# A change to a kernel

A Trainium2 kernel in raw Bass. Each change is traced through the code before it is run; then its result is given, and at the end why.

## The inputs

From the reference program:

~~~python
D_MODEL = 1024
BATCH = 1
SEQ = 2048
DEPTH = 1
DEC_BATCH = 8
DEC_SEQ = 16
PAST_LEN = 1024
CHUNK = 64
HG_HEADS = 4
HG_DK = 128
HG_DV = 128
HG_WIDTH = HG_HEADS * HG_DV
RW_HEADS = 8
RW_HEAD = 64
RW_WIDTH = RW_HEADS * RW_HEAD
MIX_WIDTH = HG_WIDTH + RW_WIDTH
HG_PROJ = 2 * HG_HEADS * HG_DK + 2 * HG_WIDTH
RW_PROJ = 3 * RW_WIDTH
IN_WIDTH = HG_PROJ + RW_PROJ
RW_DECAY_LORA = 64
RW_ICLR_LORA = 64
RW_VRES_LORA = 32
RW_GATE_LORA = 128
N_GROUPS = 4
EXPERTS_PER_GROUP = 8
N_EXPERTS = N_GROUPS * EXPERTS_PER_GROUP
TOP_K = 2
D_EXPERT = 512
MOE_BLOCK = 128
NORM_EPS = 1e-6
RW_GN_EPS = 64e-5
kernel_name = 'hybrid_hgrn2_rwkv7_hmoe_stream_step'
~~~

The reference program's inputs, by name, type and shape:

~~~text
x_prompt: float32 [1, 2048, 1024]
x_sample: float32 [8, 16, 1024]
state_hgrn: float32 [1, 8, 4, 128, 128]
state_rwkv: float32 [1, 8, 8, 64, 64]
state_shift: float32 [1, 8, 1024]
c_prompt: float32 [1, 1024]
c_sample: float32 [8, 1024]
w_ada: float32 [1, 1024, 6144]
b_ada: float32 [1, 6144]
norm_mix_w: float32 [1, 1024]
norm_ffn_w: float32 [1, 1024]
w_in: float32 [1, 1024, 3584]
w_out: float32 [1, 1024, 1024]
hg_lb_logits: float32 [1, 512]
hg_norm_w: float32 [1, 512]
rw_mu_proj: float32 [1, 1536]
rw_mu_lora: float32 [1, 3, 1024]
rw_w0: float32 [1, 512]
rw_w1: float32 [1, 1024, 64]
rw_w2: float32 [1, 64, 512]
rw_a0: float32 [1, 512]
rw_a1: float32 [1, 1024, 64]
rw_a2: float32 [1, 64, 512]
rw_g1: float32 [1, 1024, 128]
rw_g2: float32 [1, 128, 512]
rw_mu_vres: float32 [0, 1024]
rw_v0: float32 [0, 512]
rw_v1: float32 [0, 1024, 32]
rw_v2: float32 [0, 32, 512]
rw_kk: float32 [1, 512]
rw_ka: float32 [1, 512]
rw_rk: float32 [1, 8, 64]
rw_ln_w: float32 [1, 512]
rw_ln_b: float32 [1, 512]
router_g_w: float32 [1, 1024, 4]
router_g_b: float32 [1, 4]
router_e_w: float32 [1, 4, 1024, 8]
router_e_b: float32 [1, 4, 8]
w_gate: float32 [1, 32, 1024, 512]
w_up: float32 [1, 32, 1024, 512]
w_down: float32 [1, 32, 512, 1024]
final_norm_w: float32 [1024]
~~~

## The kernel

This version passes the check below. Parts that the changes do not touch are left out, as marked.

~~~python
# ... lines 1 to 3 stand in the diff
from concourse import mybir
from concourse.bass import ds
F32 = mybir.dt.float32
I32 = mybir.dt.int32
U32 = mybir.dt.uint32
ALU = mybir.AluOpType
ACT = mybir.ActivationFunctionType
AX = mybir.AxisListType
D = 1024
KD = D // 128
SEQ = 2048
NSEQ, DEC = 8, 16
T = SEQ + NSEQ * DEC
NT = T // 128
# ... lines 18 to 35 left out
N_RK, N_HK = 5, 10
# ... lines 37 to 47 left out
    return np.concatenate([x.astype(np.float32) for x in out + levels + levels_t], axis=1)
# ... lines 49 to 76 left out
def load_hk(eng, t, f, out, landed, parts=((0, N_HK),)):
# ... lines 78 to 81 left out
def project(nc, t, bonus, ends, normed, held, early):
    names = []
    with ExitStack() as ctx:
        def sb(name, shape, dt=F32):
            return ctx.enter_context(nc.sbuf_tensor("pj_" + name, shape, dt))
        sems = {}
        def ev(name):
            if name not in sems:
                sems[name] = sem_of(nc, names, "pj_" + name)
            return sems[name]
# ... lines 92 to 108 left out
        ident = held["ident"]
# ... lines 110 to 120 left out
        carry = sb("carry", [128, 3])
        stat = sb("stat", [128, 2, 4])
        one = sb("one", [128, 1])
        spare = rk[:, :, :].rearrange("p a b -> p (a b)").rearrange("p (a n) -> p a n", n=D)
# ... lines 125 to 201 left out
        def _(eng):
            eng.dma_start(ident[:, :], t["const"][:, 128 * C_ID:128 * C_ID + 128]).then_inc(ev("small_in"), 16)
# ... lines 204 to 271 left out
            for n, c, g in pairs():
# ... lines 273 to 275 left out
                rows = slice(N_RK * 128 * c, N_RK * 128 * (c + 1))
# ... lines 277 to 279 left out
                for s0, s1, ws in ((0, N_LEVELS, w), (N_LEVELS, N_HK, w)) if g < NG - 1 else ((0, low, w), (low, N_LEVELS, LAST), (N_LEVELS, N_HK, w)):
                    rows = slice((N_HK * c + s0) * 128, (N_HK * c + s1) * 128)
# ... lines 282 to 300 left out
        def _(eng):
# ... lines 302 to 411 left out
            for n, c, g in pairs():
# ... lines 413 to 423 left out
                if m is not None:
                    eng.wait_ge(ev("wt_in"), 32)
                    rows = hT_cols(m)
# ... lines 427 to 454 left out
        def _(eng):
# ... lines 456 to 527 left out
            for n, c, g in pairs():
                w, k0 = width(g), token(g)
                def scaled(out, bank, mu, name):
# ... lines 531 to 591 left out
        def _(eng):
            count = 0
            vstep = ev("vector_step")
            def step(ins):
                nonlocal count
                count += 1
                ins.then_inc(vstep, 1)
# ... lines 599 to 632 left out
            def keep_h(m):
# ... lines 634 to 639 left out
                for a in range(2):
                    dst = hT_cols(m)[:, 4 * a:4 * a + 4, :].rearrange("p k (s t) -> p k s t", s=NSEQ)
                    scale, shift = [mod_T[:, :, 32 * (2 * kind + a) + 1:32 * (2 * kind + a) + 9].unsqueeze(3).to_broadcast([128, 4, NSEQ, DEC]) for kind in (1, 0)]
# ... lines 643 to 691 left out
            def keep_bonus(n, c, g):
                eng.wait_ge(ev("bonus_made"), n + 1)
                for odd in range(2):
                    tiles = [ck // 2 for ck in chunks(g) if ck % 2 == odd]
                    q0, q1 = tiles[0] - chunks(g)[0] // 2, tiles[-1] + 1 - chunks(g)[0] // 2
                    rows = slice(64 * odd, 64 * odd + 64)
# ... lines 698 to 799 left out
def recur(nc, t, bonus, ends, normed, held, held_in, early):
    names = []
    names.extend(early.values())
    with ExitStack() as ctx:
        def sb(name, shape, dt=F32):
            return ctx.enter_context(nc.sbuf_tensor("re_" + name, shape, dt))
        sems = {}
        def ev(name):
            if name not in sems:
                sems[name] = sem_of(nc, names, "re_" + name)
            return sems[name]
# ... lines 811 to 814 left out
        rows = sb("rows", [128, 2, 512])
        ident = held["ident"][:, :]
# ... lines 817 to 951 left out
        def _(eng):
# ... lines 953 to 1028 left out
            def product(f, kind, banks, h, c):
                p, o = f % 2, 128 * (h // 2)
                rows = across(c) if kind == RK_B0 else chunk(c)
# ... lines 1032 to 1196 left out
            def quarter(g):
# ... lines 1198 to 1272 left out
            for pair in range(2):
                eng.wait_ge(ev("std_values"), 2)
                for n in range(2):
                    for h in range(8):
                        o = slice(256 * n + 64 * (h // 2), 256 * n + 64 * (h // 2) + 64)
                        for g in (2 * pair, 2 * pair + 1):
                            rows = quarter(g ^ 2)
# ... lines 1280 to 1288 left out
        def _(eng):
# ... lines 1290 to 1301 left out
            def keep_tok(f, n):
# ... lines 1303 to 1305 left out
                for c in range(2):
                    rows = across(c) if n == 1 else chunk(c)
# ... lines 1308 to 1387 left out
            eng.activation(rst[:, 2, :], rst[:, 2, :], ACT.Exp, scale=-0.5).then_inc(ev("y_root"), 1)
# ... lines 1389 to 1395 left out
        def _(eng):
            def finish_y(b):
                p = b % 2
                eng.wait_ge(ev("y_root"), b + 1)
                eng.tensor_tensor(heads(yc[:, :], 8), heads(yc[:, :], 8), rst[:, 2, :].unsqueeze(2).to_broadcast([128, 8, RW_N]), ALU.mult).then_inc(ev("y_step"), 1)
                eng.wait_ge(ev("y_step"), 3 * b + 1)
                eng.tensor_tensor(yc[:, :], yc[:, :], rows[:, 0, :], ALU.mult).then_inc(ev("y_step"), 1)
# ... lines 1403 to 1422 left out
            for n in range(2):
                cols = even[:, n, :]
                eng.tensor_tensor(qbd[n][:, :, :], qbb[p][:, :, :], cols.unsqueeze(1).to_broadcast([128, 4, 128]), ALU.mult).then_inc(ev("back_masked"), 1)
                eng.tensor_tensor(ard[n][:, :, :, :], rkf[TAIL % 3][:, :, RK_A0:RK_A1 + 1, :],
                                  cols.unsqueeze(1).unsqueeze(1).to_broadcast([128, 4, 2, 128]), ALU.mult).then_inc(ev("back_masked"), 1)
# ... lines 1428 to 1434 left out
        def _(eng):
            count = 0
            vstep = ev("vector_step")
            def step(ins):
                nonlocal count
                count += 1
                ins.then_inc(vstep, 1)
# ... lines 1442 to 1448 left out
            eng.sem_inc(ev("zeroed"), 1)
# ... lines 1450 to 1475 left out
            def mask_products(f, n):
# ... lines 1477 to 1481 left out
                for c in range(2):
                    rows = (across(c), chunk(c))[n // 2]
# ... lines 1484 to 1491 left out
            def mask_y(f, lv):
                eng.wait_ge(ev("y_made"), before(f, 5) + lv)
                for g in range(2):
                    src = P_C[:, 256 * g:256 * g + 256] if lv == 1 else (P_C, P_D)[g][:, 0:256]
                    eng.copy_predicated(every_other(Y[lv - 1], g), level_mask(C_LEVEL_T, lv).bitcast(U32).unsqueeze(1).to_broadcast([128, 4, CH]),
                                        heads(src, 4)).then_inc(ev("y_kept"), 1)
            def mask_score(f, n):
                eng.wait_ge(ev("score_made"), before(f, 7) + n + 1)
                src, out = heads(P_ST[:, 256:512], 4), att[f % 2][:, :, :]
                if n == 0:
                    eng.tensor_tensor(out, src, eye[:, :].unsqueeze(1).to_broadcast([128, 4, CH]), ALU.mult).then_inc(ev("scored"), 1)
                else:
                    eng.wait_ge(ev("scored"), before(f, 7) + n)
                    eng.copy_predicated(out, level_mask(C_LEVEL, n - 1).bitcast(U32).unsqueeze(1).to_broadcast([128, 4, CH]), src).then_inc(ev("scored"), 1)
            def keep_xtf(f):
                eng.wait_ge(ev("xtf_made"), f + 1)
                for g in range(2):
                    eng.tensor_tensor(every_other(XTF[f % 2], g), heads((P_A, P_B)[g][:, 256:512], 4),
                                      eye[:, :].unsqueeze(1).to_broadcast([128, 4, CH]), ALU.subtract).then_inc(ev("xtf_kept"), 1)
# ... lines 1511 to 1515 left out
            def o_scale(b):
# ... lines 1517 to 1520 left out
                eng.tensor_tensor(heads(mix[p][:, 0:512], 4), heads(P_O[:, :], 4), hst[:, 1, :].unsqueeze(2).to_broadcast([128, 4, 128]), ALU.mult).then_inc(ev("o_scaled"), 1)
# ... lines 1522 to 1525 left out
            def y_centre(b):
# ... lines 1527 to 1535 left out
                eng.tensor_tensor(by_parity(yc[:, :]), y8, mean.unsqueeze(3).to_broadcast([128, 2, 4, RW_N]), ALU.subtract).then_inc(ev("y_centred"), 1)
# ... lines 1537 to 1541 left out
            def y_bonus(b):
# ... lines 1543 to 1550 left out
                eng.tensor_tensor(vb[:, :], vb[:, :], rows[:, 1, :], ALU.add).then_inc(ev("bonus_ready"), 1)
# ... lines 1552 to 1631 left out
N_GROUPS, PER_GROUP = 4, 8
N_EXPERTS = N_GROUPS * PER_GROUP
TOP_K = 2
NR = N_GROUPS + N_EXPERTS
N_SMALL = 4 + N_GROUPS
D_EXPERT = 512
BLOCK = 32
# ... lines 1639 to 1645 stand in the diff
    for n in matrices:
        src = t[("w_gate", "w_up", "w_down")[n]][0, ds(e, 1)].rearrange("e (p k) n -> p (e k) n", p=128)
        eng.dma_start(gate_up[:, n, :, :] if n < 2 else down[:, :, :], src).then_inc(loaded[n], 16)
def merge(nc, t, expert, gates, wgu, wd, loaded, held, held_in, tables):
    names = []
    with ExitStack() as ctx:
        def sb(name, shape, dt=F32):
            return ctx.enter_context(nc.sbuf_tensor("merge_" + name, shape, dt))
        sems = {}
        def ev(name):
            if name not in sems:
                sems[name] = sem_of(nc, names, "merge_" + name)
            return sems[name]
        wr, wr_bias, ident, iota = [held[name] for name in ("wr", "wr_bias", "ident", "iota")]
        names.append(held_in)
        w = sb("w", [128, KD, D])
        maps = sb("maps", [128, 2, 3, D])
# ... lines 1663 to 1665 left out
        x1 = sb("x1", [128, 2, D])
        h2 = sb("h2", [128, 2, D])
# ... lines 1668 to 1675 left out
        pick = sb("pick", [128, N_GROUPS, PER_GROUP])
        es = sb("es", [128, PER_GROUP])
        ex = sb("ex", [128, 8])
        zeros = sb("zeros", [128, D])
# ... lines 1680 to 1685 left out
        def tiles(eng, body):
# ... lines 1687 to 1694 left out
        def _(eng):
            def at_tile(i, n):
                return n * 128 if i is None else i * 256 + n * 128
            def load_m(i, n):
                if n >= 2:
                    eng.wait_ge(ev("m_turned"), at(i, 2, n - 1))
                eng.dma_start(m_in[:, n % 2, :], t["mix"][ds(at_tile(i, n), 128), :]).then_inc(ev(f"m_in{n % 2}"), 16)
            def load_x(i, n):
                if i is None and n == NT - 1:
                    src = t["x_sample"].rearrange("b t d -> (b t) d")
                else:
                    src = t["x_prompt"][0, ds(at_tile(i, n), 128), :]
                eng.dma_start(x[:, n % 2, :], src).then_inc(ev(f"x_in{n % 2}"), 16)
            def body(i, n):
                p = n % 2
                eng.wait_ge(ev("x1_ready"), at(i, 2, n + 1))
                eng.dma_start(t["x1"][ds(at_tile(i, n), 128), :], x1[:, p, :]).then_inc(ev(f"x1_out{p}"), 16)
                if not (i is None and n + 3 > NT - 1):
                    load_m(i, n + 3)
# ... lines 1714 to 1724 stand in the diff
                            eng.dma_start(maps[DEC * s:DEC * s + DEC, 1, a, :],
                                          t["mods"][1 + s:2 + s, row * D:row * D + D].to_broadcast([DEC, D])).then_inc(ev("sample_maps_in"), 16)
                if i is None:
                    for e, matrix in {0: [(0, 0)], 1: [(0, 1)], NT - 3: [(0, 2), (1, 0)], NT - 2: [(1, 1)], NT - 1: [(1, 2)]}.get(n, []):
                        load_expert(eng, t, e, wgu[e], wd[e], loaded[e], [matrix])
            load_m(None, 0)
            load_m(None, 1)
            for half in range(2):
                for part in range(2):
                    k, c = slice(4 * part, 4 * part + 4), slice(512 * half, 512 * half + 512)
                    eng.dma_start(w[:, k, c], t["w_out"][0].rearrange("(k p) n -> p k n", p=128)[:, k, c]).then_inc(ev(f"w_in{half}{part}"), 16)
            load_x(None, 0)
            for n, row in enumerate((GATE1, SCALE2, SHIFT2)):
                eng.dma_start(maps[:, 0, n, :], t["mods"][0:1, row * D:row * D + D].to_broadcast([128, D])).then_inc(ev("maps_in"), 16)
            load_x(None, 1)
            load_m(None, 2)
            for n, c in enumerate((C_ID, C_CUM, C_ONES)):
                eng.dma_start(tables["const"][:, n, :], t["const"][:, 128 * c:128 * c + 128]).then_inc(ev("tables_in"), 16)
            eng.dma_start(tables["iota"][:, :], t["iota"]).then_inc(ev("tables_in"), 16)
# ... lines 1744 to 1750 stand in the diff
        @block.tensor
        def _(eng):
            def turn_m(i, n):
# ... lines 1754 to 1756 left out
                for k in range(KD):
                    ins = eng.transpose(PT0[:, k, :], m_in[:, n % 2, 128 * k:128 * k + 128], ident[:, :])
# ... lines 1759 to 1777 left out
            def logits(i, n):
# ... lines 1779 to 1783 left out
                for k in range(KD):
                    for c in range(2):
                        tokens = slice(64 * c, 64 * c + 64)
# ... lines 1787 to 1802 left out
        def _(eng):
# ... lines 1804 to 1819 left out
            def body(i, n):
# ... lines 1821 to 1825 left out
                if n >= 2:
                    eng.wait_ge(ev(f"h2_out{n % 2}"), at(i, 16, 16 * (n // 2)))
                    eng.wait_ge(ev("h2_turned"), at(i, 2, n - 1))
                eng.activation(h2[:, n % 2, :], x1[:, n % 2, :], ACT.Square, accum_out=stat[:, 0:1]).then_inc(ev("squared"), 1)
# ... lines 1830 to 1832 left out
                eng.activation(stat[:, 3:4], stat[:, 2:3], ACT.Exp, scale=-0.5).then_inc(ev("root_ready"), 1)
# ... lines 1834 to 1842 left out
        def _(eng):
            count = 0
            vstep = ev("vector_step")
            def step(ins):
                nonlocal count
                count += 1
                ins.then_inc(vstep, 1)
# ... lines 1850 to 1856 left out
            def norm(i, n):
# ... lines 1858 to 1865 left out
                eng.tensor_tensor(x1[:, p, :], PO[:, :, :].rearrange("p a b -> p (a b)"), m[:, 0, :], ALU.mult).then_inc(ev("out_read"), 1)
                eng.wait_ge(ev("out_read"), at(i, 2, n + 1))
                eng.wait_ge(ev(f"x_in{p}"), at(i, 16, 16 * (n // 2 + 1)))
                eng.tensor_tensor(x1[:, p, :], x1[:, p, :], x[:, p, :], ALU.add).then_inc(ev("x1_ready"), 1)
                eng.wait_ge(ev("squared"), at(i, 2, n + 1))
                eng.tensor_scalar(stat[:, 1:2], stat[:, 0:1], 1.0 / D, NORM_EPS, ALU.mult, ALU.add).then_inc(ev("var_ready"), 1)
# ... lines 1872 to 1874 left out
                eng.tensor_tensor(h2[:, p, :], h2[:, p, :], m[:, 2, :], ALU.add).then_inc(ev("h2_ready"), 1)
# ... lines 1876 to 1924 left out
            eng.memset(zeros[:, :], 0.0).then_inc(ev("zeros_made"), 1)
# ... lines 1926 to 1930 left out
def experts(nc, t, expert, gates, wgu, wd, loaded, tables):
    names = []
    with ExitStack() as ctx:
        def sb(name, shape, dt=F32):
            return ctx.enter_context(nc.sbuf_tensor("moe_" + name, shape, dt))
        sems = {}
        def ev(name):
            if name not in sems:
                sems[name] = sem_of(nc, names, "moe_" + name)
            return sems[name]
        NA = NT * TOP_K
        names += loaded[0] + loaded[1]
        KE = D_EXPERT // 128
# ... lines 1944 to 1953 stand in the diff
        blocks_f = sb("blocks_f", [128, 2, N_EXPERTS])
        first_f = sb("first_f", [128, N_EXPERTS])
# ... lines 1956 to 1971 stand in the diff
        sg = sb("sg", [128, 128])
        hid = sb("hid", [128, 128])
        hT = sb("hT", [128, KE, BLOCK])
        y = [sb(f"y{p}", [128, 256]) for p in range(2)]
        PTY = ctx.enter_context(nc.psum_tensor("moe_PTY", [128, 2, 512], F32))
        PG = ctx.enter_context(nc.psum_tensor("moe_PG", [128, 2, 512], F32))
        PH = ctx.enter_context(nc.psum_tensor("moe_PH", [128, 2, 512], F32))
# ... lines 1979 to 1990 stand in the diff
        PLACE_GROUPS = ((0, 9), (9, 17), (17, 26), (26, NA))
        def total(eng):
            return eng.value_load(table[0:1, N_EXPERTS // 2:N_EXPERTS // 2 + 1], min_val=MIN_BLOCKS * N_EXPERTS, max_val=MAX_BLOCKS)
        def blocks_of_pair(eng, i):
            packed = eng.value_load(table[0:1, ds(i, 1)], min_val=0, max_val=PACK * PACK * (MAX_BLOCKS + 1) - 1)
            return packed // (PACK * PACK), packed // PACK % PACK, packed % PACK
        with nc.Block() as block:
            @block.sync
            def _(eng):
                def load_pair(i):
                    before, first, second = blocks_of_pair(eng, i - 1)
                    for p in range(2):
                        done = before + first if p == 0 else before + first + second
                        eng.wait_ge(ev("gu_made"), done)
                        load_expert(eng, t, i * 2 + p, wgu[p], wd[p], loaded[p], range(2))
# ... lines 2006 to 2025 stand in the diff
                    eng.dma_start(dst, out[n % 3]).then_inc(ev(f"out{n % 3}"), 16)
                for p in range(3):
                    eng.wait_ge(ev(f"out{p}"), 16 * len(range(p, NT, 3)))
            @block.vector
            def _(eng):
                count = 0
                vstep = ev("vector_step")
                def step(ins):
                    nonlocal count
                    count += 1
                    ins.then_inc(vstep, 1)
                    eng.wait_ge(vstep, count)
# ... lines 2038 to 2043 left out
                eng.sem_inc(ev("member_ready"), 1)
# ... lines 2045 to 2071 left out
                eng.sem_inc(ev("table_ready"), 1)
# ... lines 2073 to 2079 left out
                step(eng.tensor_copy(dest[:, :, :], dest_f[:, :, :]))
                flat = dest[:, :, :].rearrange("p a b -> p (a b)")
                step(eng.tensor_scalar(block_i[:, :], flat, 5, None, ALU.logical_shift_right))
                step(eng.tensor_copy(block_f[:, :], block_i[:, :]))
                step(eng.scalar_tensor_tensor(place[:, :], block_f[:, :], -float(BLOCK), dest_f[:, :, :].rearrange("p a b -> p (a b)"),
                                              ALU.mult, ALU.add))
                for a0, a1 in PLACE_GROUPS:
                    a, n_a = slice(a0, a1), a1 - a0
# ... lines 2088 to 2112 stand in the diff
                eng.wait_ge(ev("gathered0"), 16)
                turn_x(0)
                n_pairs = total(eng) // 2
                with eng.Fori(0, n_pairs) as i:
                    for p in range(2):
                        g = i * 2 + p
                        eng.wait_ge(ev(f"gathered{1 - p}"), i * 16 + (16 + 16 * p))
                        eng.wait_ge(ev("gu_made"), g + 1)
                        turn_x(1 - p)
# ... lines 2122 to 2132 stand in the diff
                        eng.wait_ge(ev(f"out{n % 3}"), 16 * (n // 3))
# ... lines 2134 to 2143 stand in the diff
                    if n >= 2:
                        normalise(n - 2)
                normalise(NT - 2)
                normalise(NT - 1)
            @block.scalar
# ... lines 2149 to 2159 stand in the diff
                    for p in range(2):
# ... lines 2161 to 2181 stand in the diff
                        eng.wait_ge(ev("final_ready"), n - 2)
                    eng.activation(squares, sums[n % 3], ACT.Square, accum_out=m[:, 0:1]).then_inc(ev("final_squared"), 1)
                    eng.wait_ge(ev("final_squared"), n + 1)
                    eng.activation(m[:, 1:2], m[:, 0:1], ACT.Ln, scale=1.0 / D, bias=eps[:, :]).then_inc(ev("final_log"), 1)
                    eng.wait_ge(ev("final_log"), n + 1)
                    eng.activation(m[:, 2:3], m[:, 1:2], ACT.Exp, scale=-0.5).then_inc(ev("final_root"), 1)
            @block.gpsimd
            def _(eng):
                eng.memset(eps[:, :], NORM_EPS).then_inc(ev("eps_ready"), 1)
                eng.wait_ge(ev("table_ready"), 1)
                n_blocks = total(eng)
                eng.wait_ge(ev("rows_ready"), 1)
# ... lines 2194 to 2229 stand in the diff
                by_expert = member[:, :, :].rearrange("p n e -> p e n")
                for h, experts_of in enumerate((slice(0, CUT), slice(CUT, N_EXPERTS))):
# ... lines 2232 to 2238 stand in the diff
                        ins = eng.matmul(PH[32 * q:32 * q + 32, 0, 0:MAX_BLOCKS + 1], is_place[:, n, :], is_block[:, n, :], start=(n < 4), stop=(n >= NA - 4))
# ... lines 2240 to 2245 stand in the diff
                    eng.wait_ge(ev("hid_ready"), g + 1)
                    for k in range(KD):
                        for q in range(4):
                            ins = eng.matmul(PG[32 * q:32 * q + 32, 0, 0:256].rearrange("p (a b) -> p a b", a=2), xT[:, k, :], wgu[p][:, :, k, 128 * q:128 * q + 128],
                                             start=(k == 0), stop=(k == KD - 1))
                    ins.then_inc(ev("gu_made"), 1)
                def down(g, p):
                    eng.wait_ge(ev("hT_made"), g)
                    eng.wait_ge(ev("y_kept"), g + 1)
# ... lines 2255 to 2258 left out
                    ins.then_inc(ev("y_made"), 1)
# ... lines 2260 to 2265 left out
                def next_expert(g, i, p):
                    for matrix in range(2):
                        eng.wait_ge(loaded[p][matrix], i * 16 + 16)
                    eng.sem_inc(ev("expert_begun"), 1)
# ... lines 2270 to 2272 left out
                    eng.sem_inc(ev("down_begun"), 1)
# ... lines 2274 to 2280 left out
                with eng.Fori(1, N_EXPERTS // 2) as i:
                    before, first, second = blocks_of_pair(eng, i)
                    next_expert(before, i, 0)
                    rest_of_expert(before, first, 0)
                    next_expert(before + first, i, 1)
# ... lines 2286 to 2305 stand in the diff
    holding = ExitStack()
    shapes = {"wr": [KD, NR], "wr_bias": [NR], "ident": [128], "iota": [N_EXPERTS]}
    held = {name: holding.enter_context(nc.sbuf_tensor(f"held_{name}", [128] + shape, F32, side="right")) for name, shape in shapes.items()}
    held_in = nc.alloc_semaphore("held_in")
    early = {name: nc.alloc_semaphore(f"early_{name}") for name in ("rk0", "rk1", "hk0")}
    with nc.sbuf_tensor("bonus", [128, NT, 8], F32) as bonus, nc.sbuf_tensor("ends", [128, 2, 4, N_ENDS], F32) as ends, \
            nc.sbuf_tensor("normed", [128, KD, 1 + T], F32) as normed:
        project(nc, t, bonus, ends, normed, held, early)
        recur(nc, t, bonus, ends, normed, held, held_in, early)
    with nc.sbuf_tensor("expert", [128, NT, TOP_K], F32) as expert, nc.sbuf_tensor("gates", [128, NT, TOP_K], F32) as gates:
        with ExitStack() as ctx:
            wgu = [ctx.enter_context(nc.sbuf_tensor(f"wgu{p}", [128, 2, KD, D_EXPERT], F32)) for p in range(2)]
            wd = [ctx.enter_context(nc.sbuf_tensor(f"wd{p}", [128, D_EXPERT // 128, D], F32)) for p in range(2)]
# ... lines 2319 to 2321 left out
            merge(nc, t, expert, gates, wgu, wd, loaded, held, held_in, tables)
            holding.close()
            experts(nc, t, expert, gates, wgu, wd, loaded, tables)
SCRATCH = {
    "mods": ((1 + NSEQ, ADA), F32),
    "rk": ((4 * N_RK * 128, T), F32),
    "hk": ((4 * N_HK * 128, T), F32),
# ... lines 2329 to 2336 stand in the diff
    ("new_hgrn_p", (1, 1, HG_HEADS, 128, 128)), ("new_rwkv_p", (1, 1, RW_HEADS, RW_N, RW_N)), ("shift_p", (1, 1, D)),
    ("new_hgrn_s", (1, NSEQ, HG_HEADS, 128, 128)), ("new_rwkv_s", (1, NSEQ, RW_HEADS, RW_N, RW_N)), ("shift_s", (1, NSEQ, D)),
]
# ... lines 2340 to 2345 left out
def shape_constants():
    tok = np.arange(128)[:, None] + 128 * np.arange(NT)[None, :]
    return {
        "const": constants(),
        "reset": resets(),
# ... lines 2351 to 2357 stand in the diff
    from concourse.bass_utils import run_bass_kernel_spmd
    nc = bacc.Bacc("TRN2", target_bir_lowering=False, num_devices=1)
    arrays, t = {}, {}
    given = {name: np.ascontiguousarray(inputs[name]) for name in INPUTS}
# ... lines 2362 to 2365 left out
    for name, (shape, dt) in SCRATCH.items():
        t[name] = nc.dram_tensor(f"scratch_{name}", shape, dt, kind="Internal").ap()
    for name, shape in OUTPUTS:
# ... lines 2369 to 2372 left out
~~~

## The check

Each version is built for the chip and then run in the instruction-level simulator with its race detector on. The run must end, and the outputs must be finite and agree with the reference within bounds. A version can fail by a data race, a semaphore race, a deadlock, NaN or inf, wrong values, a read of memory that it has not written, or a refusal by the build. The simulator fills memory that was never written with NaN and refuses most reads of bytes that still belong to an earlier tile.

## Change 1, to the kernel above

~~~diff
--- before.py
+++ after.py
@@ -1,3 +1,4 @@
+import math
 from contextlib import ExitStack
 import numpy as np
 import concourse.bass as bass
@@ -1639,7 +1640,6 @@
 MIN_BLOCKS = 2
 MAX_BLOCKS = T * TOP_K // BLOCK + MIN_BLOCKS * N_EXPERTS
 N_IOTA = 256
-N_KEPT = 12
 PACK = 128
 LOWEST = -3.0e38
 def load_expert(eng, t, e, gate_up, down, loaded, matrices=range(3)):
@@ -1714,11 +1714,12 @@
                 if not (i is None and n + 2 > NT - 1):
                     load_x(i, n + 2)
                 eng.wait_ge(ev("h2_ready"), at(i, 2, n + 1))
-                eng.dma_start(t["h2"][ds(at_tile(i, n), 128), :], h2[:, p, :]).then_inc(ev(f"h2_out{p}"), 16)
+                eng.dma_start(t["h2"][ds(at_tile(i, n) + BLOCK, 128), :], h2[:, p, :]).then_inc(ev(f"h2_out{p}"), 16)
                 if i is None and n == 0:
                     eng.wait_ge(ev("zeros_made"), 1)
-                for part in range(3):
-                    eng.dma_start(t["y_rows"][ds(at_tile(i, n) * 3 + 128 * part, 128), :], zeros[:, :]).then_inc(ev("zeros_out"), 16)
+                    for name in ("h2", "acc"):
+                        eng.dma_start(t[name][0:BLOCK, :], zeros[0:BLOCK, :]).then_inc(ev("zeros_out"), 16)
+                eng.dma_start(t["acc"][ds(at_tile(i, n) + BLOCK, 128), :], zeros[:, :]).then_inc(ev("zeros_out"), 16)
                 if i is None and n < 2:
                     for s in range(4 * n, 4 * n + 4):
                         for a, row in enumerate((GATE1, SCALE2, SHIFT2)):
@@ -1744,7 +1745,7 @@
             eng.dma_start(tables["tokens"][:, :, :].rearrange("p a b -> p (a b)"), t["token_ids"]).then_inc(ev("tables_in"), 16)
             tiles(eng, body)
             eng.wait_ge(ev("tables_in"), 80)
-            eng.wait_ge(ev("zeros_out"), 16 * 3 * NT)
+            eng.wait_ge(ev("zeros_out"), 16 * (2 + NT))
             for p in range(2):
                 eng.wait_ge(ev(f"x1_out{p}"), 16 * ((NT + 1 - p) // 2))
                 eng.wait_ge(ev(f"h2_out{p}"), 16 * ((NT + 1 - p) // 2))
@@ -1944,10 +1945,18 @@
         const, iota, tokens = [tables[name] for name in ("const", "iota", "tokens")]
         quarters = sb("quarters", [128, 4, BLOCK])
         of_quarters = sb("of_quarters", [128, MAX_BLOCKS + 1])
-        onehot = sb("onehot", [128, NT, TOP_K, N_EXPERTS])
-        member = sb("member", [128, NT, N_EXPERTS])
+        tiles = sb("tiles", [128, 3 + NT, D])
+        used = 0
+        def part(*shape):
+            nonlocal used
+            size = math.prod(shape)
+            flat = tiles[:, :, :].rearrange("p a n -> p (a n)")[:, used:used + size]
+            used += size
+            return flat
+        onehot = part(NT, TOP_K, N_EXPERTS).rearrange("p (a b e) -> p a b e", a=NT, b=TOP_K)
+        member = part(NT, N_EXPERTS).rearrange("p (a e) -> p a e", a=NT)
         CUT = 512 // NT
-        carry = sb("carry", [128, N_EXPERTS, NT])
+        carry = part(N_EXPERTS, NT).rearrange("p (e a) -> p e a", a=NT)
         blocks_i = sb("blocks_i", [128, N_EXPERTS], I32)
         odd = sb("odd", [128, 2], I32)
         odd_f = sb("odd_f", [128, 1])
@@ -1956,16 +1965,22 @@
         table = sb("table", [128, N_EXPERTS // 2 + 1], I32)
         dest_f = sb("dest_f", [128, NT, TOP_K])
         dest = sb("dest", [128, NT, TOP_K], I32)
+        of_gates = sb("of_gates", [128, MAX_BLOCKS + 1])
+        gate_rows = sb("gate_rows", [128, MAX_BLOCKS + 1])
+        gate_row = sb("gate_row", [128, 2])
+        to_row = sb("to_row", [128, 2], I32)
         block_i = sb("block_i", [128, NA], I32)
         block_f = sb("block_f", [128, NA])
         place = sb("place", [128, NA])
-        is_place = sb("is_place", [128, NA, BLOCK])
-        is_block = sb("is_block", [128, NA, MAX_BLOCKS + 1])
+        is_place = part(NA, BLOCK).rearrange("p (a b) -> p a b", b=BLOCK)
+        gate_place = part(NA, BLOCK).rearrange("p (a b) -> p a b", b=BLOCK)
+        is_block = part(NA, MAX_BLOCKS + 1).rearrange("p (a b) -> p a b", b=MAX_BLOCKS + 1)
         rows = sb("rows", [128, MAX_BLOCKS + 4], I32)
         row = sb("row", [128, 4], I32)
         share = sb("share", [128, 4])
-        x1 = sb("x1", [128, N_KEPT, D])
+        x1, maps = tiles[:, 3:3 + NT, :], tiles[:, 0:3, :]
         quarter = sb("quarter", [128, 1])
+        unused = sb("unused", [128, 1])
         restart = sb("restart", [128, N_EXPERTS, NT])
         xg = [sb(f"xg{p}", [128, 256]) for p in range(2)]
         xT = sb("xT", [128, KD, BLOCK])
@@ -1979,12 +1994,9 @@
         PY = PTY[:, 1, 0:256]
         within = PG[:, :, :].rearrange("p a b -> p (a b)")[:, 0:NT * N_EXPERTS].rearrange("p (n e) -> p n e", e=N_EXPERTS)
         ident = const[:, 0, :]
-        N_PICK = 6
-        maps = is_block[:, :, :].rearrange("p a b -> p (a b)")[:, 0:3 * D].rearrange("p (a n) -> p a n", a=3)
         spare = [wgu[p][:, a, 2 * k:2 * k + 2, :].rearrange("p k n -> p (k n)") for p in range(2) for a in range(2) for k in range(KD // 2)]
-        pick = [spare[2 * n:2 * n + 2] for n in range(N_PICK)]
-        out, squares = spare[2 * N_PICK:2 * N_PICK + 3], spare[2 * N_PICK + 3]
-        xs = [x1[:, n, :] if n < N_KEPT else wd[(n - N_KEPT) // 4][:, (n - N_KEPT) % 4, :] for n in range(NT)]
+        spare += [wd[p][:, k, :] for p in range(2) for k in range(KE)]
+        added, out, squares = spare[0:NT], spare[NT:NT + 3], spare[NT + 3]
         mean = sb("mean", [128, 3, 4])
         eps = sb("eps", [128, 1])
         sums = [bank[:, :, :].rearrange("p a n -> p (a n)") for bank in (PTY, PG, PH)]
@@ -2006,20 +2018,18 @@
                         eng.wait_ge(ev("y_made"), done + 1)
                         load_expert(eng, t, i * 2 + p, wgu[p], wd[p], loaded[p], range(2, 3))
                 eng.wait_ge(ev("table_ready"), 1)
-                with eng.Fori(1, 1 + N_KEPT) as i:
+                with eng.Fori(1, N_EXPERTS // 2) as i:
                     load_pair(i)
                     eng.dma_start(x1[:, ds(i - 1, 1), :].rearrange("p a n -> p (a n)"), t["x1"][ds(i * 128 - 128, 128), :]).then_inc(ev("x1_in"), 16)
-                with eng.Fori(1 + N_KEPT, N_EXPERTS // 2) as i:
-                    load_pair(i)
-                eng.wait_ge(ev("rows_made"), 1)
+                for n in range(N_EXPERTS // 2 - 1, NT):
+                    eng.dma_start(x1[:, n, :], t["x1"][128 * n:128 * n + 128, :]).then_inc(ev("x1_in"), 16)
                 eng.dma_start(maps[:, 0, :], t["mods"][0:1, GATE2 * D:GATE2 * D + D].to_broadcast([128, D])).then_inc(ev("maps_in"), 16)
                 eng.dma_start(maps[:, 2, :], t["final_norm_w"].rearrange("(o n) -> o n", o=1).to_broadcast([128, D])).then_inc(ev("maps_in"), 16)
                 for s in range(NSEQ):
                     eng.dma_start(maps[DEC * s:DEC * s + DEC, 1, :], t["mods"][1 + s:2 + s, GATE2 * D:GATE2 * D + D].to_broadcast([DEC, D])).then_inc(ev("sample_map_in"), 16)
-                eng.wait_ge(ev("x1_in"), 16 * N_KEPT)
-                eng.wait_ge(ev("y_made"), total(eng) + 1)
-                for n in range(N_KEPT, NT):
-                    eng.dma_start(xs[n], t["x1"][128 * n:128 * n + 128, :]).then_inc(ev("rest_in"), 16)
+                eng.wait_ge(ev("scattered"), total(eng) * 16 + 32)
+                for n in range(NT):
+                    eng.dma_start(added[n], t["acc"][BLOCK + 128 * n:BLOCK + 128 * n + 128, :]).then_inc(ev(f"added_in{n % 4}"), 16)
                 for n in range(NT):
                     eng.wait_ge(ev("final_ready"), n + 1)
                     dst = t["y_prompt"][0, 128 * n:128 * n + 128, :] if n < NT - 1 else t["y_sample"].rearrange("b t d -> (b t) d")
@@ -2088,25 +2098,37 @@
                     nb = MAX_BLOCKS + 1
                     step(eng.tensor_tensor(is_block[:, a, :], iota[:, 0:nb].unsqueeze(1).to_broadcast([128, n_a, nb]),
                                            block_f[:, a].unsqueeze(2).to_broadcast([128, n_a, nb]), ALU.is_equal))
-                    step(eng.tensor_tensor(is_place[:, a, :], iota[:, 0:BLOCK].unsqueeze(1).to_broadcast([128, n_a, BLOCK]),
+                    step(eng.tensor_tensor(gate_place[:, a, :], iota[:, 0:BLOCK].unsqueeze(1).to_broadcast([128, n_a, BLOCK]),
                                            place[:, a].unsqueeze(2).to_broadcast([128, n_a, BLOCK]), ALU.is_equal))
-                    step(eng.tensor_tensor(is_place[:, a, :], is_place[:, a, :],
+                    step(eng.tensor_tensor(is_place[:, a, :], gate_place[:, a, :],
                                            tokens[:, :, :].rearrange("p a b -> p (a b)")[:, a].unsqueeze(2).to_broadcast([128, n_a, BLOCK]), ALU.mult))
                     eng.sem_inc(ev("places_ready"), 1)
-                step(eng.tensor_scalar(dest[:, :, :], dest_f[:, :, :], float(BLOCK), None, ALU.add))
+                    step(eng.tensor_tensor(gate_place[:, a, :], gate_place[:, a, :],
+                                           gates[:, :, :].rearrange("p a b -> p (a b)")[:, a].unsqueeze(2).to_broadcast([128, n_a, BLOCK]), ALU.mult))
+                    eng.sem_inc(ev("gates_placed"), 1)
                 step(eng.tensor_tensor(quarter[:, :], const[:, 1, BLOCK - 1:BLOCK], const[:, 1, 2 * BLOCK - 1:2 * BLOCK], ALU.add))
                 step(eng.tensor_tensor(quarter[:, :], quarter[:, :], const[:, 1, 3 * BLOCK - 1:3 * BLOCK], ALU.add))
                 step(eng.tensor_scalar(quarter[:, :], quarter[:, :], -1.0, 3.0, ALU.mult, ALU.add))
+                step(eng.scalar_tensor_tensor(unused[:, :], quarter[:, :], 1.0 - 4 * BLOCK, tokens[:, 0, 0:1], ALU.mult, ALU.add))
+                step(eng.tensor_scalar(unused[:, :], unused[:, :], -4.0 * BLOCK, None, ALU.add))
+                step(eng.tensor_copy(rows[:, 0:1], unused[:, :]))
+                step(eng.memset(y[0][:, :], 0.0))
                 step(eng.memset(PY, 0.0))
                 eng.wait_ge(ev("quarters_made"), 1)
                 step(eng.tensor_copy(of_quarters[:, :], PH[:, 0, 0:MAX_BLOCKS + 1]))
                 eng.sem_inc(ev("quarters_kept"), 1)
                 eng.wait_ge(ev("rows_made"), 1)
-                step(eng.tensor_scalar(rows[:, 0:MAX_BLOCKS + 1], PG[:, 0, 0:MAX_BLOCKS + 1], 4.0, quarter[:, :], ALU.mult, ALU.add))
+                step(eng.tensor_scalar(rows[:, 1:MAX_BLOCKS + 2], PG[:, 0, 0:MAX_BLOCKS + 1], quarter[:, :], unused[:, :], ALU.add, ALU.max))
                 eng.sem_inc(ev("rows_ready"), 1)
-                def keep_y(g, p, stored):
+                eng.wait_ge(ev("gates_made"), 1)
+                step(eng.tensor_copy(of_gates[:, :], PH[:, 1, 0:MAX_BLOCKS + 1]))
+                eng.sem_inc(ev("gates_kept"), 1)
+                eng.wait_ge(ev("gates_spread"), 1)
+                step(eng.tensor_copy(gate_rows[:, :], PG[:, 1, 0:MAX_BLOCKS + 1]))
+                eng.sem_inc(ev("gate_rows_ready"), 1)
+                def keep_y(g, p):
                     eng.wait_ge(ev("y_made"), g)
-                    eng.wait_ge(ev(f"y{p}_out"), stored * 64 + 64)
+                    eng.wait_ge(ev("y_free"), g)
                     eng.tensor_copy(y[p][:, :], PY[:, :]).then_inc(ev("y_kept"), 1)
                 def turn_x(p):
                     eng.transpose(xT[:, :, :], xg[p][:, :].rearrange("p (i k) -> p k i", k=KD)).then_inc(ev("xT_made"), 1)
@@ -2122,11 +2144,12 @@
                         eng.wait_ge(ev("sigmoid_made"), g + 1)
                         eng.tensor_tensor(sg[:, :], sg[:, :], PG[:, 0, 0:128], ALU.mult).then_inc(ev("silu_made"), 1)
                         eng.wait_ge(ev("silu_made"), g + 1)
-                        eng.tensor_tensor(hid[:, :], sg[:, :], PG[:, 0, 128:256], ALU.mult).then_inc(ev("hid_ready"), 1)
-                        keep_y(g + 1, 1 - p, i)
+                        eng.wait_ge(ev("gate_row_ready"), g + 1)
+                        eng.scalar_tensor_tensor(hid[:, :], sg[:, :], gate_row[:, p:p + 1], PG[:, 0, 128:256], ALU.mult, ALU.mult).then_inc(ev("hid_ready"), 1)
+                        keep_y(g + 1, 1 - p)
                         eng.wait_ge(ev("hid_ready"), g + 2)
                         eng.transpose(hT[:, :, :], hid[:, :].rearrange("p (i k) -> p k i", k=KE)).then_inc(ev("hT_made"), 1)
-                keep_y(n_pairs * 2 + 1, 1, n_pairs)
+                keep_y(n_pairs * 2 + 1, 1)
                 def normalise(n):
                     eng.wait_ge(ev("final_root"), n + 1)
                     if n >= 3:
@@ -2134,10 +2157,8 @@
                     eng.scalar_tensor_tensor(out[n % 3], sums[n % 3], mean[:, n % 3, 2:3], maps[:, 2, :], ALU.mult, ALU.mult).then_inc(ev("final_ready"), 1)
                 eng.wait_ge(ev("maps_in"), 32)
                 for n in range(NT):
-                    a, b = pick[n % N_PICK]
-                    eng.wait_ge(ev("scaled"), n + 1)
-                    eng.scalar_tensor_tensor(a, b, gates[:, n, 1:2], a, ALU.mult, ALU.add).then_inc(ev("rows_summed"), 1)
-                    eng.wait_ge(ev("rows_summed"), n + 1)
+                    a = added[n]
+                    eng.wait_ge(ev(f"added_in{n % 4}"), 16 * (n // 4 + 1))
                     if n == NT - 1:
                         eng.wait_ge(ev("sample_map_in"), 16 * NSEQ)
                     eng.tensor_tensor(a, a, maps[:, n // (NT - 1), :], ALU.mult).then_inc(ev("rows_gated"), 1)
@@ -2149,11 +2170,6 @@
             def _(eng):
                 eng.preload_act_table_set("sigmoid_and_others")
                 eng.wait_ge(ev("table_ready"), 1)
-                def store_y(g, p):
-                    eng.wait_ge(ev("y_kept"), g + 2)
-                    for n in range(4):
-                        eng.dma_start(t["y_rows"][ds(g * BLOCK, BLOCK), 256 * n:256 * n + 256], y[p][32 * n:32 * n + 32, :]).then_inc(ev(f"y{p}_out"), 16)
-                    eng.sem_inc(ev("store_begun"), 1)
                 n_blocks = total(eng)
                 n_pairs = n_blocks // 2
                 with eng.Fori(0, n_pairs) as i:
@@ -2161,21 +2177,9 @@
                         g = i * 2 + p
                         eng.wait_ge(ev("gu_made"), g + 1)
                         eng.activation(sg[:, :], PG[:, 0, 0:128], ACT.Sigmoid).then_inc(ev("sigmoid_made"), 1)
-                        store_y(g, 1 - p)
-                store_y(n_pairs * 2, 1)
-                eng.wait_ge(ev("y0_out"), n_pairs * 64 + 64)
-                eng.wait_ge(ev("y1_out"), n_pairs * 64 + 128)
-                eng.sem_inc(ev("all_stored"), 1)
                 eng.preload_act_table_set("natural_log_exp_and_others")
-                def scale(n):
-                    eng.wait_ge(ev(f"picked{n % N_PICK}"), 32 * (n // N_PICK + 1))
-                    a = pick[n % N_PICK][0]
-                    eng.activation(a, a, ACT.Copy, scale=gates[:, n, 0:1]).then_inc(ev("scaled"), 1)
                 eng.wait_ge(ev("eps_ready"), 1)
-                scale(0)
                 for n in range(NT):
-                    if n + 1 < NT:
-                        scale(n + 1)
                     m = mean[:, n % 3, :]
                     eng.wait_ge(ev("sum_ready"), n + 1)
                     if n >= 3:
@@ -2194,36 +2198,47 @@
                 def gather(p):
                     eng.sem_inc(ev("gather_begun"), 1)
                     eng.indirect_dma_start(xg[p][:, :], None, t["h2"].rearrange("t (q c) -> (t q) c", q=4), bass.IndirectOffsetOnAxis(ap=row[:, p:p + 1], axis=0)).then_inc(ev(f"gathered{p}"), 16)
+                def scatter(p):
+                    eng.sem_inc(ev("scatter_begun"), 1)
+                    eng.indirect_dma_start(t["acc"].rearrange("t (q c) -> (t q) c", q=4), bass.IndirectOffsetOnAxis(ap=to_row[:, p:p + 1], axis=0), y[p][:, :], None,
+                                           compute_op=ALU.add).then_inc(ev("scattered"), 16)
                 for p in range(2):
-                    eng.tensor_copy(row[:, p:p + 1], rows[:, p:p + 1]).then_inc(ev("row_ready"), 1)
+                    eng.tensor_copy(row[:, p:p + 1], rows[:, p + 1:p + 2]).then_inc(ev("row_ready"), 1)
                     eng.wait_ge(ev("row_ready"), p + 1)
                     gather(p)
+                eng.tensor_copy(to_row[:, 0:1], rows[:, 0:1]).then_inc(ev("to_row_ready"), 1)
+                eng.wait_ge(ev("to_row_ready"), 1)
+                scatter(0)
+                eng.wait_ge(ev("gate_rows_ready"), 1)
                 n_pairs = n_blocks // 2
                 with eng.Fori(0, n_pairs) as i:
                     for p in range(2):
                         eng.wait_ge(ev(f"gathered{p}"), i * 16 + 16)
-                        eng.tensor_copy(row[:, p:p + 1], rows[:, ds(i * 2 + (p + 2), 1)]).then_inc(ev("row_ready"), 1)
+                        eng.tensor_copy(row[:, p:p + 1], rows[:, ds(i * 2 + (p + 3), 1)]).then_inc(ev("row_ready"), 1)
                         eng.wait_ge(ev("row_ready"), i * 2 + (p + 3))
                         eng.wait_ge(ev("xT_made"), i * 2 + (p + 1))
                         gather(p)
+                        eng.wait_ge(ev("hid_ready"), i * 2 + (p + 1))
+                        eng.tensor_copy(gate_row[:, p:p + 1], gate_rows[:, ds(i * 2 + p, 1)]).then_inc(ev("gate_row_ready"), 1)
+                        eng.wait_ge(ev("scattered"), i * 32 + (16 * p + 16))
+                        eng.sem_inc(ev("y_free"), 1)
+                        eng.tensor_copy(to_row[:, 1 - p:2 - p], rows[:, ds(i * 2 + p, 1)]).then_inc(ev("to_row_ready"), 1)
+                        eng.wait_ge(ev("to_row_ready"), i * 2 + (p + 2))
+                        eng.wait_ge(ev("y_kept"), i * 2 + (p + 2))
+                        scatter(1 - p)
                 for p in range(2):
                     eng.wait_ge(ev(f"gathered{p}"), n_pairs * 16 + 16)
-                eng.wait_ge(ev("all_stored"), 1)
-                eng.sem_inc(ev("pick_begun"), 1)
-                for n in range(NT):
-                    if n >= N_PICK:
-                        eng.wait_ge(ev("sum_ready"), n - N_PICK + 1)
-                    for j in range(TOP_K):
-                        eng.indirect_dma_start(pick[n % N_PICK][j], None, t["y_rows"][:, :], bass.IndirectOffsetOnAxis(ap=dest[:, n, j:j + 1], axis=0)).then_inc(ev(f"picked{n % N_PICK}"), 16)
-                for p in range(N_PICK):
-                    eng.wait_ge(ev(f"picked{p}"), 32 * len(range(p, NT, N_PICK)))
+                eng.wait_ge(ev("scattered"), n_pairs * 32 + 16)
+                eng.tensor_copy(to_row[:, 1:2], rows[:, ds(n_pairs * 2, 1)]).then_inc(ev("to_row_ready"), 1)
+                eng.wait_ge(ev("to_row_ready"), n_pairs * 2 + 2)
+                eng.wait_ge(ev("y_kept"), n_pairs * 2 + 2)
+                scatter(1)
             @block.tensor
             def _(eng):
                 eng.wait_ge(ev("member_ready"), 1)
                 for name in ("hid_ready", "y_made", "y_kept"):
                     eng.sem_inc(ev(name), 1)
-                for p in range(2):
-                    eng.sem_inc(ev(f"y{p}_out"), 64)
+                eng.sem_inc(ev("y_free"), 1)
                 flat = member[:, :, :].rearrange("p a e -> p (a e)")
                 eng.matmul(PG[:, 0, :], const[:, 1, :], flat[:, 0:512], start=True, stop=True)
                 eng.matmul(PG[:, 1, 0:32], const[:, 1, :], flat[:, 512:544], start=True, stop=True)
@@ -2232,7 +2247,16 @@
                     n = NT * (experts_of.stop - experts_of.start)
                     ins = eng.matmul(PTY[:, h, 0:n].rearrange("p (e n) -> p e n", n=NT), const[:, 2, :], by_expert[:, experts_of, :], start=True, stop=True)
                 ins.then_inc(ev("counted"), 1)
+                def gates_of(g):
+                    eng.wait_ge(ev("gates_placed"), g + 1)
+                    for n in range(*PLACE_GROUPS[g]):
+                        q = n % 4
+                        ins = eng.matmul(PH[32 * q:32 * q + 32, 1, 0:MAX_BLOCKS + 1], gate_place[:, n, :], is_block[:, n, :], start=(n < 4), stop=(n >= NA - 4))
+                    if g == len(PLACE_GROUPS) - 1:
+                        ins.then_inc(ev("gates_made"), 1)
                 for g, (a0, a1) in enumerate(PLACE_GROUPS):
+                    if g > 1:
+                        gates_of(g - 2)
                     eng.wait_ge(ev("places_ready"), g + 1)
                     for n in range(a0, a1):
                         q = n % 4
@@ -2240,6 +2264,10 @@
                 ins.then_inc(ev("quarters_made"), 1)
                 eng.wait_ge(ev("quarters_kept"), 1)
                 eng.matmul(PG[:, 0, 0:MAX_BLOCKS + 1], quarters[:, :, :].rearrange("p a b -> p (a b)"), of_quarters[:, :], start=True, stop=True).then_inc(ev("rows_made"), 1)
+                gates_of(len(PLACE_GROUPS) - 2)
+                gates_of(len(PLACE_GROUPS) - 1)
+                eng.wait_ge(ev("gates_kept"), 1)
+                eng.matmul(PG[:, 1, 0:MAX_BLOCKS + 1], quarters[:, :, :].rearrange("p a b -> p (a b)"), of_gates[:, :], start=True, stop=True).then_inc(ev("gates_spread"), 1)
                 eng.wait_ge(ev("rows_ready"), 1)
                 def gate_up(g, p):
                     eng.wait_ge(ev("xT_made"), g + 1)
@@ -2286,20 +2314,18 @@
                     rest_of_expert(before + first, second, 1)
                 n_blocks = total(eng)
                 down(n_blocks, 1)
-                eng.wait_ge(ev("all_stored"), 1)
-                eng.wait_ge(ev("x1_in"), 16 * N_KEPT)
+                eng.wait_ge(ev("y_kept"), n_blocks + 2)
+                eng.wait_ge(ev("x1_in"), 16 * NT)
                 for n in range(NT):
-                    if n == N_KEPT:
-                        eng.wait_ge(ev("rest_in"), 16 * (NT - N_KEPT))
                     if n >= 3:
                         eng.wait_ge(ev("final_ready"), n - 2)
                     for h in range(2):
                         o = slice(512 * h, 512 * h + 512)
-                        eng.matmul(sums[n % 3][:, o], ident, xs[n][:, o], start=True, stop=False)
+                        eng.matmul(sums[n % 3][:, o], ident, x1[:, n, o], start=True, stop=False)
                     eng.wait_ge(ev("rows_gated"), n + 1)
                     for h in range(2):
                         o = slice(512 * h, 512 * h + 512)
-                        ins = eng.matmul(sums[n % 3][:, o], ident, pick[n % N_PICK][0][:, o], start=False, stop=True)
+                        ins = eng.matmul(sums[n % 3][:, o], ident, added[n][:, o], start=False, stop=True)
                     ins.then_inc(ev("sum_ready"), 1)
     finish(nc, names)
 def program(nc, t):
@@ -2329,8 +2355,8 @@
     "tm": ((T, 1536), F32),
     "mix": ((T, D), F32),
     "x1": ((T, D), F32),
-    "h2": ((T, D), F32),
-    "y_rows": ((3 * 128 * NT, D), F32),
+    "h2": ((BLOCK + T, D), F32),
+    "acc": ((BLOCK + T, D), F32),
 }
 OUTPUTS = [
     ("y_prompt", (1, SEQ, D)), ("y_sample", (NSEQ, DEC, D)),
@@ -2351,7 +2377,7 @@
         "even": np.stack([np.broadcast_to((np.arange(128) // DEC % 2 == n), (128, 128)) for n in range(2)], axis=1).reshape(128, 256).astype(np.float32),
         "even_row": np.stack([np.arange(128) // DEC % 2 == n for n in range(2)], axis=1).astype(np.float32),
         "iota": np.broadcast_to(np.arange(N_IOTA, dtype=np.float32), (128, N_IOTA)).copy(),
-        "token_ids": np.repeat(tok, TOP_K, axis=1).astype(np.float32),
+        "token_ids": np.repeat(4 * (BLOCK + tok), TOP_K, axis=1).astype(np.float32),
     }
 def kernel(**inputs):
     import concourse.bacc as bacc
~~~

### Trace

1. Hunks in order.
- `math` is imported and `N_KEPT` dropped.
- Merge sync: h2 rows move down by BLOCK=32. `acc` is zeroed in place of `y_rows`, and `zeros_out` total becomes 16*(2+NT).
- Experts buffers: `tiles` [128,20,1024] carries `onehot`, `member`, `carry`, `is_place`, `gate_place`, `is_block`, and later `maps` and `x1`. New small tiles: `of_gates`, `gate_rows`, `gate_row`, `to_row`, `unused`.
- `spare` gains the wd rows; `added`, `out`, `squares` are cut from it.
- Sync: all 17 x1 tiles load during the expert loop, then `acc` loads into `added` on `added_in{n%4}`.
- Vector: gates are placed, `rows` shifts by one column, `hid` is scaled by `gate_row`, `keep_y` waits `y_free`.
- Scalar: `store_y` and `scale` are removed.
- GpSimd: accumulating scatters on `scattered`; the picks are removed.
- Tensor: `gates_of` into PH bank 1, spread into PG bank 1; the final sums read `x1` and `added`.
- Scratch: `h2` and `acc` are (BLOCK+T, D); `token_ids` become 4*(32+tok).

2. DRAM rows. The last tile writes rows 32+2048 to 2207, and BLOCK+T = 2208. Rows 0..31 of both tensors are zeroed by two extra DMAs, so 2+17 completions match `16 * (2 + NT)`. Every row is written before use.

3. Does `tiles` overlap live data? MAX_BLOCKS = 136+64 = 200, so a block row has 201 entries. The parts total 1088+544+544+1088+1088+34*201 = 11186 of 20480 elements. `x1[:, n]` begins at 3072+1024n, so tiles 0 to 7 lie over the parts. The x1 load at i=1 follows `load_pair(1)`, whose `gu_made` wait needs a `gate_up`. `gate_up` stands behind all `gates_of` matmuls and the `gates_kept` and `rows_ready` waits on TensorE. The parts are dead by then. The loop loads 0..14 and the static loop 15 and 16, giving `16 * NT`. `maps` comes later still. Closed. Space falls: about 89.5 KB of separate tiles gives way to 81920 bytes plus under 3 KB.

4. Index arithmetic. For partition p=32q+r, `unused` = -127q + 4(32+p) - 128 = 4r+q, distinct over 0..127. A used slot gives 4(32+tok)+q, at least 128; an empty one gives q, and `ALU.max` lifts it to 4r+q. The Trainium skill's DMA page says repeated destination indices in one scatter lose additions. A block holds one expert, and a token's two choices are taken to be different experts, so real rows differ; dump rows differ too. Both pointer scalars are fp32, and only one tensor input is in PSUM. Closed.

5. The block pipeline. `rows[:, 0:1]` is the dump row and block b sits in column b+1. `scatter(0)` sends the zeroed `y[0]`, reaching `scattered`=16.
At g=0, GpSimd waits 16, raises `y_free` from 1 to 2, copies column 0, and waits `y_kept`>=2. Vector's `keep_y(1, 1)` needs `y_made`>=1 and `y_free`>=1, both seeded by TensorE, and brings `y_kept` to 2.
At g=1, `scattered`>=32, column 1 is block 0, and `y[0]` is kept only after `y_free`>=2, which follows `scattered`>=16.
At g=2, `y[1]` needs `y_free`>=3, raised after `scattered`>=32.
At the end, `scattered` >= 32n+16, column 2n is block 2n-1, and `y_kept` is 1+2n+1. The sync total 16*2n+32 agrees.
Each scatter is waited on before the next, so accumulates never overlap and partial counts do not mix.

6. Can the new waits form a cycle? GpSimd at g needs `xT_made`>=g+1 and `hid_ready`>=g+1, which is block g-1's hid because of the seed. Vector at g needs `gate_row_ready`>=g+1, given before GpSimd's `y_kept` wait. The gather for block g+2 is issued ahead of the scatter wait. `gate_row[p]` is overwritten only after block g-1's hid, later than its reader g-2. No cycle. The `y_free` seed precedes GpSimd's first increment, which stands behind `rows_ready` and hence `rows_made` on TensorE.

7. PSUM. `gates_of` writes PH bank 1, and vector reads PH bank 0 between `quarters_made` and `quarters_kept`, when no `gates_of` matmul runs; `start=(n < 4)` clears each of four quadrants once. The spread writes PG bank 1 after `within` has been consumed. `gate_up` uses PG bank 0 after `rows_ready`. `hid` has one PSUM tensor input. These are different banks or ordered accesses. Closed.

8. The final buffers. `spare` has 16+8=24 entries; `added` takes 0..16, `out` 17..19, `squares` 20. The loads wait for all scatters, thus for the final `y_kept` and the last `down`, so the weights are no longer read. Every `acc` addition has landed as well.

9. The load semaphores. Sync runs `for n in range(NT): eng.dma_start(added[n], ...).then_inc(ev(f"added_in{n % 4}"), 16)` with no wait between trips. On `added_in0` the transfers n=0, 4, 8, 12 and 16 may all be in flight. Vector waits `eng.wait_ge(ev(f"added_in{n % 4}"), 16 * (n // 4 + 1))`: 16 for n=0, 32 for n=4, up to 80 for n=16.
Does anything hold n=4 until the wait for 16 has passed? No vector or tensor event stands in that sync loop; the first one is `final_ready`, after all 17 issues.
Does issue on one sync queue order the increments? The Trainium skill's DMA page says completion is not FIFO per issuing engine, that one DMA adds its 16 in pieces from up to 16 engines, and that two in-flight DMAs sharing a semaphore can satisfy the earlier threshold with increments of the later. So 16 can be made from, say, 15 of n=0 and one of n=4, while part of `added[0]` has not landed.

10. Is that pattern used elsewhere in the printed code? The removed picks waited `sum_ready` before reusing one of six semaphores. `out{n % 3}` is reissued only after `final_ready`, which follows the wait on the earlier output. `load_m` waits `m_turned`. `x1_in` and `maps_in` are waited on only at their totals. The added loads alone wait on partial sums of a shared counter with several transfers outstanding. The last wait on each semaphore is a full total, but the earlier ones are not.

11. Weighing. Indices, scatter order, PSUM and buffer reuse hold. The fault is step 9: on `added_in0` to `added_in3`, intermediate thresholds can be met by increments of different DMAs. The same gap leaves the multiply of `added[n]` unordered with its load, but the ambiguous wait is its cause and the form a detector would name first. Typical in-order arrival may still give right values, so the failure hangs on the race check. The forecast is a semaphore race at the `added_in` waits.

Verdict before the run: it fails with a semaphore race (chance of passing: 24 in 100).

### Result

The version failed with a semaphore race.

~~~text
SemaphoreRace: DVE (I-19607) waits for semaphore $113 moe_added_in0 >= 16, which can be met by SP (I-19327) (incremented it to 16) and also by SP (I-19335) (incremented it to 48): on hardware the wait may pass after either.
~~~

## Trying a fix

Step 9 found this fault. The DVE wait for 16 on `moe_added_in0` belongs to n=0; SP (I-19327) reaches 16, and SP (I-19335), reaching 48, fits n=8. Each reissue on a semaphore must follow its preceding full count; an SP wait supplies that without additional semaphores.

~~~diff
--- before.py
+++ after.py
@@ -2030,4 +2030,6 @@
                 eng.wait_ge(ev("scattered"), total(eng) * 16 + 32)
                 for n in range(NT):
+                    if n >= 4:
+                        eng.wait_ge(ev(f"added_in{n % 4}"), 16 * (n // 4))
                     eng.dma_start(added[n], t["acc"][BLOCK + 128 * n:BLOCK + 128 * n + 128, :]).then_inc(ev(f"added_in{n % 4}"), 16)
                 for n in range(NT):
~~~

Before load n, SP waits for all loads n-4 and earlier on that semaphore, so its increments follow those counted by every earlier DVE threshold. The waits need only DMAs already issued, so they add no cycle, and neither semaphores nor SBUF grow. The scatter, `y_free` and `out` counts appear ordered. What remains is a second fault hidden by this first message, perhaps in the accumulating scatter or the reuse of `tiles`; a pass is more likely. Chance of passing: 83 in 100.

The patched version passed the check.

The run confirms that the wait before each reissue clears the race; the patched version was not run on a chip. The patch cures the fault, but at most four of these loads are now in flight, so it gives up the overlap of all seventeen. "Each reissue on a semaphore must follow its preceding full count" is too wide: `x1_in` is reissued without such a wait, safely, because its only wait is at `16 * NT`.

## Why change 1 failed

The Trainium skill's DMA page gives the rule: two DMAs in flight on one semaphore can fill an earlier threshold between them. Before the change, `picked{n % N_PICK}` was reused for a later tile only behind `sum_ready`, and `rest_in` was waited on only at its total. A run on a chip could give wrong values: the page reports stale partitions on trn2 from this pattern, and the multiply of `added[n]` could read bytes not yet landed. The chip outcome was not run.

The trace in hindsight. Step 9 decided it; step 10 supported it by contrasting the other semaphores.

Step 10 holds for the printed lines: `scattered` and `gathered{p}` are also waited on at partial sums, but only one transfer on each is outstanding at a time.

Step 4 rested on an assumption that a token's two experts differ; the selection is left out. The patched version leaves what steps 2 to 8 describe unchanged, so the simulator raised nothing against the scatter pipeline, the buffer reuse or the row arithmetic.

To carry over. When several DMAs are issued without a wait between them, check that every wait on their shared semaphore counts all the increments that may arrive before it passes. Otherwise give each transfer its own semaphore, or order each later transfer on it after that wait, or after the increments that the wait counts.
